# A change to a kernel

A Trainium2 kernel in raw Bass. Each change is traced through the code before it is run; then its result is given, and at the end why.

## The inputs

From the reference program:

~~~python
D_MODEL = 1024
BATCH = 1
SEQ = 256
DEPTH = 2
DEC_BATCH = 8
DEC_SEQ = 1
PAST_LEN = 2048
PAGE_SIZE = 128
MIX_WIDTH = D_MODEL
HG_WIDTH = MIX_WIDTH // 2
HG_HEADS = 4
HG_DK = HG_WIDTH // HG_HEADS
HG_DV = HG_DK
POOL_WIDTH = MIX_WIDTH - HG_WIDTH
POOL_WINDOWS = (2, 4, 8, 16)
POOL_GROUPS = len(POOL_WINDOWS)
POOL_GROUP_W = POOL_WIDTH // POOL_GROUPS
POOL_BUF = max(POOL_WINDOWS) - 1
IN_WIDTH = 4 * HG_WIDTH + POOL_WIDTH
CHUNK = 64
D_FF = 2816
N_EXPERTS = 8
TOP_K = 2
D_FF_E = 1408
N_DENSE = (DEPTH + 1) // 2
N_MOE = DEPTH // 2
EPS = 1e-6
kernel_name = "hgrn2_pool_hybrid_decoder_step"
_drawn_inputs = setup_inputs
def setup_inputs(seed: int = 0) -> dict:
    key = jax.random.key(seed)
    ks = jax.random.split(key, 24)
    f32 = jnp.float32
    def nrm(k, shape, scale):
        return jax.random.normal(k, shape, f32) * scale
    return {
        "x_prompt": nrm(ks[0], (BATCH, SEQ, D_MODEL), 1.0),
        "x_sample": nrm(ks[1], (DEC_BATCH, DEC_SEQ, D_MODEL), 1.0),
        "state_hgrn": nrm(ks[2], (DEPTH, DEC_BATCH, HG_HEADS, HG_DK, HG_DV), 0.5),
        "state_pool": nrm(ks[3], (DEPTH, DEC_BATCH, POOL_BUF, POOL_WIDTH), 1.0),
        "lb_logits": nrm(ks[4], (DEPTH, HG_WIDTH), 0.5),
        "norm_mix": 1.0 + nrm(ks[5], (DEPTH, D_MODEL), 0.02),
        "w_in": nrm(ks[6], (DEPTH, D_MODEL, IN_WIDTH), D_MODEL ** -0.5),
        "w_o": nrm(ks[7], (DEPTH, MIX_WIDTH, D_MODEL), MIX_WIDTH ** -0.5),
        "hg_norm": 1.0 + nrm(ks[8], (DEPTH, HG_WIDTH), 0.02),
        "pool_w": nrm(ks[9], (DEPTH, POOL_GROUPS, POOL_GROUP_W, POOL_GROUP_W), POOL_GROUP_W ** -0.5),
        "pool_scale": 1.0 + nrm(ks[10], (DEPTH, POOL_WIDTH), 0.1),
        "norm_ffn": 1.0 + nrm(ks[11], (DEPTH, D_MODEL), 0.02),
        "ffn_w_gate": nrm(ks[12], (N_DENSE, D_MODEL, D_FF), D_MODEL ** -0.5),
        "ffn_w_up": nrm(ks[13], (N_DENSE, D_MODEL, D_FF), D_MODEL ** -0.5),
        "ffn_w_down": nrm(ks[14], (N_DENSE, D_FF, D_MODEL), D_FF ** -0.5),
        "router": nrm(ks[15], (N_MOE, D_MODEL, N_EXPERTS), D_MODEL ** -0.5),
        "moe_w_gate": nrm(ks[16], (N_MOE, N_EXPERTS, D_MODEL, D_FF_E), D_MODEL ** -0.5),
        "moe_w_up": nrm(ks[17], (N_MOE, N_EXPERTS, D_MODEL, D_FF_E), D_MODEL ** -0.5),
        "moe_w_down": nrm(ks[18], (N_MOE, N_EXPERTS, D_FF_E, D_MODEL), D_FF_E ** -0.5),
        "norm_final": 1.0 + nrm(ks[19], (D_MODEL,), 0.02),
    }
def setup_inputs(seed=0):
    import zlib
    import numpy as np
    out = dict(_drawn_inputs(seed))
    spreads = {}
    factors = {'hg_norm': 4.005, 'norm_final': 8.009, 'norm_ffn': 3.549}
    for name, (base, spread) in spreads.items():
        noise = np.random.default_rng([zlib.crc32(name.encode()), seed]).standard_normal(out[name].shape)
        drawn = base * np.exp(spread * noise) if base else spread * noise
        out[name] = __import__('jax').numpy.asarray(drawn.astype(out[name].dtype))
    for name, factor in factors.items():
        out[name] = (out[name] * factor).astype(out[name].dtype)
    return out
~~~

## The kernel

This version passes the check below. Parts that the changes do not touch are left out, as marked.

~~~python
import concourse.bass as bass
from concourse import mybir
from contextlib import ExitStack
D_MODEL = 1024
SEQ = 256
DEC = 8
DEPTH = 2
T = SEQ + DEC
KT = D_MODEL // 128
HEADS = 4
HG_WIDTH = HEADS * 128
IN_WIDTH = 5 * HG_WIDTH
# ... lines 13 to 16 left out
N_EXPERTS = 8
D_FF_E = 1408
FE = D_FF_E // 128
EPS = 1e-6
CAP = 128
SEG = 128
TOKEN_TILES = ((0, 128), (128, 128), (256, DEC))
LEVELS = (1, 2, 4, 8, 16, 32, 64)
PAD = 16
# ... lines 26 to 33 left out
RING = 4
PASSES = []
# ... lines 36 to 40 left out
PASS = {p[0]: p for p in PASSES}
GROUPS = (0, 1, 3, 2, 4)
IN0 = [PASS["in0"][1], PASS["in1"][1]]
WO0 = [PASS["out0"][1], PASS["out1"][1]]
GU0 = PASS["ffn_up0"][1]
# ... lines 46 to 55 stand in the diff
    i32 = mybir.dt.int32
    ALU = mybir.AluOpType
    ACT = mybir.ActivationFunctionType
    AX = mybir.AxisListType
    ds = bass.ds
    ctx = ExitStack()
    with ctx:
        def sb(name, shape, dt=f32):
            return ctx.enter_context(nc.sbuf_tensor("sb_" + name, shape, dt))
        def sem(name):
            return ctx.enter_context(nc.semaphore(name))
# ... lines 67 to 69 left out
        before = consts[:, C_BEFORE:C_BEFORE + 128]
# ... lines 71 to 86 left out
        w_hi = [sb(f"w_hi{i}", [128, FE, 128], f32r) for i in range(RING)]
        w_lo = [sb(f"w_lo{i}", [128, FE, 128], f32r) for i in range(RING)]
# ... lines 89 to 107 left out
        def at(name, shape, offset, dt=f32):
# ... lines 109 to 123 left out
        up = at("up", [128, 4, PAD + T], 67072)
# ... lines 125 to 149 left out
        packed = at("packed", [128, N_EXPERTS, 2, KT * CAP], 0, f32r)
        slot_hot = at("slot_hot", [128, N_EXPERTS, T], 65536, f32r)
        act_e = at("act_e", [128, D_FF_E], 73984)
# ... lines 153 to 159 stand in the diff
        h_lo = at("h_lo", [128, 3, D_MODEL], 104192, f32r)
        token_hot = at("token_hot", [128, 3, N_EXPERTS, CAP], 91904, f32r)
        greater = at("greater", [128, 3, N_EXPERTS, N_EXPERTS], 41728)
# ... lines 163 to 174 left out
        bank = [ctx.enter_context(nc.psum_tensor(f"bank{i}", [128, 512], f32)) for i in range(8)]
        consts_in = sem("consts_in"); tables_in = sem("tables_in"); vecs_in = sem("vecs_in"); x_in = sem("x_in")
        state_in = sem("state_in"); past_in = sem("past_in"); pool_w_in = sem("pool_w_in")
        raw_full = [sem(f"raw_full{i}") for i in range(RING)]
        hi_done = sem("hi_done"); lo_done = sem("lo_done"); unit_used = sem("unit_used"); bank_read = sem("bank_read")
# ... lines 180 to 203 left out
        placed = sem("placed"); hot = sem("hot"); hot_turned = sem("hot_turned"); hot_copied = sem("hot_copied")
        logits_scaled = sem("logits_scaled"); tokens_turned = sem("tokens_turned"); rstd_turned = sem("rstd_turned")
        head_full = [sem(f"head_full{i}") for i in range(RING)]
        h_turned = sem("h_turned"); h_hi_done = sem("h_hi_done"); h_lo_done = sem("h_lo_done"); h_out = sem("h_out")
# ... lines 208 to 214 stand in the diff
        all_over = sem("all_over"); all_up = sem("all_up"); all_silu = sem("all_silu"); all_act = sem("all_act"); all_down = sem("all_down"); all_added = sem("all_added")
        def unit_source(name, it, s):
            layer = int(name[-1])
            if name[:2] == "in":
                w, col = a["w_in"][layer], ds(GROUPS[it] * 512 + s * 128, 128)
            elif name[:3] == "out":
                w, col = a["w_o"][layer], ds(it * 512 + s * 128, 128)
            elif name[:6] == "ffn_up":
                w, col = (a["ffn_w_gate"], a["ffn_w_up"])[s % 2][0], ds(it * 256 + (s // 2) * 128, 128)
            else:
                half = s % 2
                w, col = a["ffn_w_down"][0, half * D_FF_E:(half + 1) * D_FF_E, :], ds(it * 256 + (s // 2) * 128, 128)
            return w[:, col].rearrange("(k p) n -> p k n", p=128)
        def wait_x(eng, version, kt):
            if version == 0:
                eng.wait_ge(x_loaded, kt + 1)
            elif version in (1, 3):
# ... lines 232 to 234 left out
        TURN = [("gate", 1, k) for k in range(KT)] + [("down", 0, k) for k in range(FE)] + [("up", 1, k) for k in range(KT)]
        SIDE = slice(288, 288 + HEADS * DEC)
        HG_SUMS = ((5, slice(0, HEADS * SEG), slice(0, SEG)), (6, slice(0, HEADS * DEC), slice(SEQ, T)), (4, slice(0, HEADS * SEG), slice(SEG, SEQ)))
        PIECES = ((0, 512), (512, 512), (1024, 384))
# ... lines 239 to 243 left out
        def raw_slot(j, turn):
            return j % RING if turn is None else (j + RING) % RAW_RING
        def wait_raw(eng, j, turn):
            if turn is None:
                eng.wait_ge(head_full[j % RING], 16 * (j // RING + 1))
            else:
                eng.wait_ge(moe_full[raw_slot(j, turn)], 16 * (TURN_UNITS // RAW_RING * turn + j // RAW_RING + 1))
        block = ctx.enter_context(nc.Block())
        @block.sync
        def _(sp):
            sp.dma_start(consts[:, 0:C_BEFORE], a["consts"][:, 0:C_BEFORE]).then_inc(consts_in, 16)
            for row, name, src in ((V_MIX, "norm_mix", "l (k p) -> (l k) p"), (V_FFN, "norm_ffn", "l (k p) -> (l k) p"),
# ... lines 256 to 258 left out
                sp.dma_start(vec_rows[row:row + view.shape[0], :], view).then_inc(vecs_in, 16)
            for name, n0, units, kts in PASSES:
                def load(it, s, check=True):
                    if check:
                        sp.wait_ge(lo_done, n0 + 4 * it + s - 3)
                    sp.dma_start(raw[s][:, 0:kts, :], unit_source(name, it, s)).then_inc(raw_full[s], 16)
# ... lines 265 to 273 left out
                else:
                    with sp.Fori(first, units // RING) as it:
                        for s in range(RING):
                            load(it, s)
                if name == "ffn_up0":
                    sp.wait_ge(state_out, 16)
                    for i in range(4):
                        sp.dma_start(state[:, 2 * i:2 * i + 2, :, :].rearrange("k b h v -> k (b h) v"),
                                     a["state_hgrn"][1, 2 * i:2 * i + 2].rearrange("b h k v -> k (b h) v")).then_inc(state_in, 16)
                    sp.wait_ge(pool_mapped, 4)
                    sp.wait_ge(tail_out, 32)
                    sp.dma_start(pool_w[:, :, :], a["pool_w"][1].rearrange("g c d -> c g d")).then_inc(pool_w_in, 16)
                    sp.dma_start(pool_past[:, :], a["state_pool"][1].rearrange("b r c -> (b r) c")).then_inc(past_in, 16)
            def load_e(j, e, kind, k, turn=None):
                u = j if turn is None else HEAD_UNITS + TURN_UNITS * turn + j
                slot_n = raw_slot(j, turn)
                if turn is None and j < RING:
# ... lines 291 to 297 stand in the diff
                else:
                    sp.wait_ge(moe_lo, u - RAW_RING + 1)
                w = a["moe_w_" + kind][0]
                src = w[ds(e, 1), 128 * k:128 * (k + 1), :].rearrange("a p n -> p (a n)")
                dst = raw_e[slot_n][:, :, :].rearrange("p a b -> p (a b)")[:, 0:src.shape[1]]
# ... lines 303 to 311 stand in the diff
                load_e(j, N_EXPERTS - 1, "down", j, turn=N_EXPERTS - 1)
            sp.wait_ge(scattered, 8)
            sp.wait_ge(route, ROUTED)
            n_rows = sp.value_load(longest_i[0:1, 0:1])
            with sp.If(n_rows > CAP):
                sp.wait_ge(y_lo_done, 2 * N_EXPERTS + 1)
                sp.dma_start(h_all[:, :, :].rearrange("p k t -> p (k t)"), h_saved).then_inc(all_in, 16)
                with sp.Fori(0, N_EXPERTS) as e:
                    with sp.Fori(0, FE) as f:
                        n = e * FE + f
                        sp.wait_ge(all_added, n * KT + KT)
                        for dst, name in ((gate_w_all, "moe_w_gate"), (up_w_all, "moe_w_up")):
                            sp.dma_start(dst[:, :, :], a[name][0][ds(e, 1), :, ds(f * 128, 128)].rearrange("a (k p) n -> p (a k) n", p=128)).then_inc(all_w, 16)
                        sp.dma_start(down_w_all[:, :], a["moe_w_down"][0][ds(e, 1), ds(f * 128, 128), :].rearrange("a p n -> p (a n)")).then_inc(all_w, 16)
            sp.end_ifs()
            for i, (_, rows) in enumerate(TOKEN_TILES):
                sp.wait_ge(y_left, i + 1)
                sp.wait_ge(y_right, i + 1)
                dst = o["y_prompt"][0, 128 * i:128 * (i + 1), :] if i < 2 else o["y_sample"][:, 0, :]
                sp.dma_start(dst, y_rows[0:rows, i, :]).then_inc(y_out, 16)
            sp.wait_ge(y_out, 16 * 3)
        @block.gpsimd
        def _(gp):
# ... lines 335 to 350 left out
            for layer in range(DEPTH):
# ... lines 352 to 354 left out
                gp.wait_ge(unit_used, IN0[L] + 1)
                gp.memset(up[:, :, 0:PAD], 0.0).then_inc(pads_zeroed, 1)
# ... lines 357 to 372 left out
                for j, half in enumerate(LEVELS + (SEG,)):
# ... lines 374 to 381 left out
                    gp.tensor_tensor(d[:, :, 0:width], b[:, :, 0:width],
                                     b[:, :, half - 1:half].broadcast_to([128, n, width]), ALU.subtract).then_inc(diff_done, 1)
# ... lines 384 to 408 left out
                if layer == 0:
                    with gp.Fori(0, FT // 2) as it:
                        for i in range(2):
                            gp.wait_ge(ffn_hi_done, 2 * it + i + 1)
                            at_ft = ds(2 * it + i, 1)
# ... lines 414 to 430 stand in the diff
            for i in range(2):
                act.dma_start(x_rows[:, i, :], a["x_prompt"][0, 128 * i:128 * (i + 1), :]).then_inc(x_in, 16)
# ... lines 433 to 443 left out
            def split(s, k, n, kts, guard=True):
                act.wait_ge(raw_full[s], 16 * (k + 1))
                if guard:
                    act.wait_ge(unit_used, n - 3)
                act.activation(w_hi[s][:, 0:kts, :], raw[s][:, 0:kts, :], ACT.Copy).then_inc(hi_done, 1)
            def weight_pass(name, body, unroll=False, peel=False):
                i = [p[0] for p in PASSES].index(name)
                _, n0, units, kts = PASSES[i]
# ... lines 452 to 480 left out
            def scale_x(version, kt):
# ... lines 482 to 485 left out
                act.activation(tile(act_hi), tile(xT), ACT.Copy, scale=gain).then_inc(norm_hi, 1)
# ... lines 487 to 495 left out
            for layer in range(DEPTH):
# ... lines 497 to 515 left out
                def exp_level(j):
                    half = (LEVELS + (SEG,))[j]
# ... lines 518 to 520 left out
                    act.activation(d[:, :, 0:half], d[:, :, 0:half], ACT.Exp, scale=-1.0).then_inc(diff_exp, 1)
                    act.activation(d[:, :, half:], right[:, :, half:], ACT.Exp).then_inc(diff_exp, 1)
# ... lines 523 to 525 left out
                def put(i):
                    act.wait_ge(scored, 17 * L + i + 1)
                    src = bank[4 + i % 4][:, :].rearrange("p (h t) -> p h t", h=HEADS)
                    if i == 16:
                        act.activation(scores_x[:, :, :], src, ACT.Copy).then_inc(scores_put, 1)
                        return
                    act.wait_ge(scores_taken, 12 * (L + 1))
                    half = LEVELS[i // 2 - 1]
# ... lines 534 to 537 left out
                def square_heads(k, src):
                    act.activation(hgo_sq[:, :, HG_SUMS[k][2]], src, ACT.Square).then_inc(hgo_squared, 1)
                for i in range(2):
                    act.wait_ge(v_turned, 2 * L + i + 1)
                    act.activation(values[:, i, :], bank[i][:, :], ACT.Copy).then_inc(v_copied, 1)
# ... lines 543 to 569 left out
                for h in range(HEADS):
                    act.wait_ge(hgo_scaled, 16 * L + 12 + h + 1)
                    act.activation(mix_hi[:, h, :], hg_tmp[:, h, :], ACT.Copy).then_inc(mix_hi_done, 1)
                for i in range(2):
                    act.wait_ge(kdec_turned, 2 * L + i + 1)
                    act.activation(kdecT[:, i, :], bank[6 + i][:, :], ACT.Copy).then_inc(kdec_copied, 1)
                def copy_final():
                    act.wait_ge(final_state, L + 1)
                    act.activation(new_state[:, :, :], bank[6][:, :].rearrange("p (h v) -> p h v", h=HEADS), ACT.Copy).then_inc(final_copied, 1)
                def copy_tail():
                    act.wait_ge(tail_turned, L + 1)
                    act.activation(pool_tail[:, :], bank[7][0:POOL_BUF + DEC, :], ACT.Copy).then_inc(tail_copied, 1)
# ... lines 582 to 602 left out
                if layer == 0:
                    inverse_root(1, 7)
                    def ffn_step(it, s):
                        if s == 0 and isinstance(it, int) and it == 0:
                            return
                        it, s = (it, s - 1) if s else (it - 1, RING - 1)
                        i = s // 2
                        if s % 2 == 0:
                            act.wait_ge(bank_read, GU0 + 4 * it + s + 1)
                            if not (isinstance(it, int) and it == 0):
                                act.wait_ge(ffn_lo_done, 2 * it + i - 1)
                            act.activation(gate_act[i][:, :], gate_in[i][:, :], ACT.Silu).then_inc(gate_done, 1)
                        else:
                            act.wait_ge(ffn_mult, 2 * it + i + 1)
                            act.activation(ffn_hi[:, ds(2 * it + i, 1), :].rearrange("p a t -> p (a t)"), gate_act[i][:, :], ACT.Copy).then_inc(ffn_hi_done, 1)
                    weight_pass("ffn_up0", ffn_step, peel=True)
                    ffn_step(FT // 2, 0)
                    def down_step(it, s):
                        if s >= 2:
                            scale_x(2, 2 * it + s - 2)
                    weight_pass("ffn_down0", down_step)
            def split_e(j, kts_cols, turn=None):
                u = j if turn is None else HEAD_UNITS + TURN_UNITS * turn + j
                jj = j if turn is None else HEAD_UNITS + j
                wait_raw(act, j, turn)
                if turn is None and j < SPLIT_RING:
                    act.wait_ge(unit_used, LAST_UNIT)
                else:
                    act.wait_ge(moe_used, u - SPLIT_RING + 1)
                act.activation(w_hi[jj % SPLIT_RING][:, 0:kts_cols, :], raw_e[raw_slot(j, turn)][:, 0:kts_cols, :], ACT.Copy).then_inc(moe_hi, 1)
            def round_packed(n):
                q, d = n // 4, n % 4
                act.wait_ge(gathered, n + 1)
                act.activation(packed[:, 2 * q:2 * q + 2, 0, 256 * d:256 * (d + 1)].rearrange("p e (d s) -> p e d s", d=2),
                               bank[gather_bank(n)][:, :].rearrange("p (d e s) -> p e d s", d=2, e=2), ACT.Copy).then_inc(packed_hi, 1)
            split_e(0, FE)
# ... lines 639 to 643 left out
            for i, (_, rows) in enumerate(TOKEN_TILES):
                for c in range(2):
                    act.wait_ge(h_turned, 2 * i + c + 1)
                    act.activation(h_hi[0:rows, i, 512 * c:512 * (c + 1)], bank[(0, 1, 2, 3, 4, 6)[2 * i + c]][0:rows, :], ACT.Copy, scale=rstd_tok[0:rows, i:i + 1]).then_inc(h_hi_done, 1)
# ... lines 648 to 667 stand in the diff
            def round_hidden(e):
                for p, (c0, width) in enumerate(PIECES):
                    act.wait_ge(hid_turned, 3 * e + p + 1)
                    act.activation(hid_hi[:, c0 // 128:(c0 + width) // 128, :], bank[3 + p][:, 0:width].rearrange("p (a b) -> p a b", b=128), ACT.Copy).then_inc(hid_hi_done, 1)
            def round_result(e, u):
                act.wait_ge(moe_used, u)
# ... lines 674 to 697 stand in the diff
                for j, (kind, _, k) in enumerate(TURN):
                    ahead = j + LOAD_AHEAD
                    if ahead < TURN_UNITS:
# ... lines 701 to 717 stand in the diff
            for j in range(LOAD_AHEAD, FE):
                split_e(j, KT, turn=N_EXPERTS - 1)
            round_result(N_EXPERTS - 1, HEAD_UNITS + TURN_UNITS * (N_EXPERTS - 1) + FE)
            act.wait_ge(route, ROUTED)
            n_rows = act.value_load(longest_i[0:1, 0:1])
            with act.If(n_rows > CAP):
                with act.Fori(0, N_EXPERTS * FE) as n:
# ... lines 725 to 738 left out
            for i, (_, rows) in enumerate(TOKEN_TILES):
                act.wait_ge(turned, i + 1)
                act.activation(y_rows[0:rows, i, 0:512], bank[i][0:rows, :], ACT.Copy, scale=rstd_tok[0:rows, i:i + 1]).then_inc(y_left, 1)
        @block.vector
        def _(dve):
# ... lines 744 to 769 left out
            def split(s, n, kts):
                dve.wait_ge(hi_done, n + 1)
                dve.tensor_tensor(w_lo[s][:, 0:kts, :], raw[s][:, 0:kts, :], w_hi[s][:, 0:kts, :].bitcast(f32), ALU.subtract).then_inc(lo_done, 1)
            def weight_pass(name, body, unroll=False):
                i = [p[0] for p in PASSES].index(name)
                _, n0, units, kts = PASSES[i]
# ... lines 776 to 808 left out
            for layer in range(DEPTH):
                L = layer
                def mixer_step(it, s):
# ... lines 812 to 817 left out
                    dve.wait_ge(unit_used, n + 1)
# ... lines 819 to 838 left out
                def side(j):
                    half = (LEVELS + (SEG,))[j]
# ... lines 841 to 850 left out
                    dve.tensor_tensor(z[:, :, :, 0:half], e[:, :, :, 0:half], k[:, :, :, 0:half], ALU.mult).then_inc(sided_done, 1)
                    dve.wait_ge(diff_exp, 16 * L + 2 * j + 2)
                    dve.tensor_tensor(z[:, :, :, half:], e[:, :, :, half:], q[:, :, :, half:], ALU.mult).then_inc(sided_done, 1)
                def take(i):
                    dve.wait_ge(scored, 17 * L + i + 1)
                    src = bank[4 + i % 4][:, :].rearrange("p (h t) -> p h t", h=HEADS)
# ... lines 857 to 861 left out
                    dve.copy_predicated(scores[:, i % 2, :, :], mask.unsqueeze(1).broadcast_to([128, HEADS, SEG]), src).then_inc(scores_taken, 1)
# ... lines 863 to 871 left out
                src, dst = up, win_a
                for j in range(4):
                    back = 1 << j
                    lo = 2 * back - 1
# ... lines 876 to 879 left out
                    dve.tensor_tensor(dst[:, j:, lo:PAD + SEQ], src[:, j:, lo:PAD + SEQ],
                                      src[:, j:, lo - back:PAD + SEQ - back], ALU.add).then_inc(windowed, 1)
                    src, dst = dst, (win_b if dst is win_a else win_a)
# ... lines 883 to 898 left out
                for g in range(4):
                    w = (win_a, win_b)[g % 2]
                    dve.tensor_tensor(w[:, g, PAD + SEQ:], bank[2][:, DEC * g:DEC * (g + 1)], up[:, g, PAD + SEQ:], ALU.add).then_inc(past_added, 1)
# ... lines 902 to 904 left out
                for g in range(4):
                    w = (win_a, win_b)[g % 2]
                    dve.wait_ge(past_added, 4 * L + g + 1)
                    dve.scalar_tensor_tensor(w[:, g, PAD:], w[:, g, PAD:], 1.0 / WINDOWS[g], up[:, g, PAD:], ALU.mult, ALU.subtract).then_inc(pooled, 1)
# ... lines 909 to 924 left out
                def out_step(it, s):
                    kt = 4 * it + s
                    dve.wait_ge(unit_used, WO0[L] + kt + 1)
# ... lines 928 to 933 left out
                if layer == 0:
                    scale_x(1, KT - 1)
                    def ffn_step(it, s):
                        i = s // 2
                        n = GU0 + 4 * it + s
                        dve.wait_ge(unit_used, n + 1)
# ... lines 940 to 947 left out
                    def down_step(it, s):
                        if s % 2:
                            dve.wait_ge(unit_used, DN0 + 4 * it + s + 1)
                            col = xT[:, ds(2 * it + s // 2, 1), :].rearrange("p a t -> p (a t)") if not isinstance(it, int) else xT[:, 2 * it + s // 2, :]
                            dve.tensor_tensor(col, bank[s - 1][:, 0:T], col, ALU.add).then_inc(bank_read, 2)
                        if s >= 2:
                            scale_x(2, 2 * it + s - 2)
                    weight_pass("ffn_down0", down_step)
            scale_m(KT - 1)
            def split_e(j, kts_cols, turn=None):
                u = j if turn is None else HEAD_UNITS + TURN_UNITS * turn + j
                jj = j if turn is None else HEAD_UNITS + j
                dve.wait_ge(moe_hi, u + 1)
                hi, lo = w_hi[jj % SPLIT_RING][:, 0:kts_cols, :], w_lo[jj % SPLIT_RING][:, 0:kts_cols, :]
                dve.tensor_tensor(lo, raw_e[raw_slot(j, turn)][:, 0:kts_cols, :], hi.bitcast(f32), ALU.subtract).then_inc(moe_lo, 1)
            def rest_of_tokens(n):
                i, c = n // 2, n % 2
                rows = TOKEN_TILES[i][1]
                dve.wait_ge(h_hi_done, n + 1)
                dve.scalar_tensor_tensor(h_lo[0:rows, i, 512 * c:512 * (c + 1)], bank[(0, 1, 2, 3, 4, 6)[n]][0:rows, :], rstd_tok[0:rows, i:i + 1],
                                         h_hi[0:rows, i, 512 * c:512 * (c + 1)].bitcast(f32), ALU.mult, ALU.subtract).then_inc(h_lo_done, 1)
            def rest_of_packed(n):
                q, d = n // 4, n % 4
                dve.wait_ge(packed_hi, n + 1)
                view = [packed[:, 2 * q:2 * q + 2, half, 256 * d:256 * (d + 1)].rearrange("p e (d s) -> p e d s", d=2) for half in range(2)]
                dve.tensor_tensor(view[1], bank[gather_bank(n)][:, :].rearrange("p (d e s) -> p e d s", d=2, e=2), view[0].bitcast(f32), ALU.subtract).then_inc(packed_lo, 1)
# ... lines 974 to 1019 left out
            def mark_slots(e0, e1):
                for i, (_, rows) in enumerate(TOKEN_TILES):
                    shape = [rows, e1 - e0, CAP]
# ... lines 1023 to 1033 left out
            step_of(dve.tensor_tensor(gates[:, :, :], first[:, :, :], tops[:, 2, :].unsqueeze(2).broadcast_to(per), ALU.mult), last=False)
            step_of(dve.tensor_tensor(second[:, :, :], second[:, :, :], tops[:, 3, :].unsqueeze(2).broadcast_to(per), ALU.mult))
            step_of(dve.tensor_tensor(gates[:, :, :], gates[:, :, :], second[:, :, :], ALU.add))
            step_of(dve.tensor_reduce(longest[:, :], bank[7][:, 24:32], AX.X, ALU.max))
            step_of(dve.tensor_copy(longest_i[:, :], longest[:, :]), last=False)
# ... lines 1039 to 1049 stand in the diff
                for p, (c0, width) in enumerate(PIECES):
                    dve.wait_ge(gate_silu, 3 * e + p + 1)
                    dve.tensor_tensor(act_e[:, c0:c0 + width], bank[3 + p][:, 0:width], act_e[:, c0:c0 + width], ALU.mult).then_inc(act_done, 1)
            def rest_of_hidden(e):
                for p, (c0, width) in enumerate(PIECES):
# ... lines 1055 to 1057 left out
            def rest_of_result(e):
                for c in range(2):
                    dve.wait_ge(y_hi_done, 2 * e + c + 1)
                    hi, lo = (packed[:, ds(e, 1), half, 512 * c:512 * (c + 1)].rearrange("p a n -> p (a n)") for half in range(2))
                    dve.scalar_tensor_tensor(lo, bank[6 + c][:, :], slot_gate[:, ds(e, 1)], hi.bitcast(f32), ALU.mult, ALU.subtract).then_inc(y_lo_done, 1)
            for j in range(2, HEAD_UNITS + LOAD_AHEAD):
                if j < HEAD_UNITS:
                    split_e(j, FE)
                else:
                    split_e(j - HEAD_UNITS, FE, turn=0)
# ... lines 1068 to 1075 stand in the diff
                    if j == 0:
                        gate_up(e, HEAD_UNITS + TURN_UNITS * e)
                    if ahead < TURN_UNITS:
                        split_e(ahead, FE if TURN[ahead][0] != "down" else KT, turn=e)
                    else:
                        split_e(ahead - TURN_UNITS, KT if last else FE, turn=e + 1)
                    if j == 5:
# ... lines 1083 to 1089 stand in the diff
            rest_of_hidden(N_EXPERTS - 1)
            for j in range(LOAD_AHEAD, FE):
                split_e(j, KT, turn=N_EXPERTS - 1)
# ... lines 1093 to 1097 left out
            with dve.If(n_rows > CAP):
# ... lines 1099 to 1101 left out
                with dve.Fori(0, N_EXPERTS) as e:
                    dve.tensor_copy(over_col[:, :], over[:, :, ds(e, 1)].rearrange("p i a -> p (i a)")).then_inc(all_col, 1)
# ... lines 1104 to 1129 left out
        def _(pe):
# ... lines 1131 to 1146 left out
            def weight_pass(name, hi, lo, part=(0, None), between=None, operand=None):
                _, n0, units, kts = PASS[name]
                halves = 2 if name[:8] == "ffn_down" else 1
                def step(it, first=False):
                    for s in range(RING):
                        n = n0 + 4 * it + s
                        half = s % halves
# ... lines 1154 to 1165 left out
                        mm.then_inc(unit_used, 1)
# ... lines 1167 to 1176 left out
            for layer in range(DEPTH):
# ... lines 1178 to 1319 left out
                for s in range(RING):
                    out_part(s, range(HEADS)).then_inc(unit_used, 1)
# ... lines 1322 to 1339 left out
            for n in range(6):
                i, c = n // 2, n % 2
                t0, rows = TOKEN_TILES[i]
                if n == 0:
                    pe.wait_ge(bank_read, LAST_UNIT)
# ... lines 1345 to 1363 left out
            def gather(n):
                q, d = n // 4, n % 4
                if n >= 6:
                    pe.wait_ge(packed_lo, n - 1)
# ... lines 1368 to 1375 left out
            def turn_hot(e):
                if e >= 2:
                    pe.wait_ge(hot_copied, e - 1)
                for i, (t0, rows) in enumerate(TOKEN_TILES):
                    mm = pe.transpose(bank[3 + (e + 1) % 2][:, t0:t0 + rows], token_hot[0:rows, i, e, :].bitcast(f32), ident[0:rows, 0:rows])
                mm.then_inc(hot_turned, 1)
            pe.wait_ge(hot, 3)
# ... lines 1383 to 1389 stand in the diff
                hi, lo = (t[jj % SPLIT_RING][:, :, :].rearrange("p a b -> p (a b)") for t in (w_hi, w_lo))
# ... lines 1391 to 1397 stand in the diff
                                       stop=(k == last and n == 2))
                mm.then_inc(moe_used, 1)
            def turn_hidden(e):
                for p, (c0, width) in enumerate(PIECES):
                    pe.wait_ge(act_done, 3 * e + 3)
                    for k in range(width // 128):
# ... lines 1404 to 1416 stand in the diff
                    for e in range(N_EXPERTS):
                        for i, (_, rows) in enumerate(TOKEN_TILES):
                            mm = pe.matmul(bank[5][:, e:e + 1], token_hot[0:rows, i, e, :].bitcast(f32), gates[0:rows, i, e:e + 1], start=(i == 0), stop=(i == 2))
                    mm.then_inc(gate_slots, 1)
                if j < N_EXPERTS:
                    turn_hot(j)
# ... lines 1423 to 1442 stand in the diff
                for half in range(2):
                    mm = pe.matmul(bank[kt][:, 0:T], packed[:, e, half, 128 * kt:128 * (kt + 1)], slot_hot[:, e, :],
                                   start=(e == 0 and half == 0), stop=(e == last and half == 1))
                return mm
            pe.wait_ge(gate_silu, 3 * N_EXPERTS)
            pe.wait_ge(y_lo_done, 2 * last + 1)
            for kt in range(3):
                for e in range(last):
                    scatter(e, kt)
            turn_hidden(last)
# ... lines 1453 to 1459 stand in the diff
            pe.wait_ge(y_lo_done, 2 * N_EXPERTS + 1)
            for kt in range(6):
                scatter(last, kt).then_inc(scattered, 1)
            for kt in range(6, KT):
                for e in range(last):
                    scatter(e, kt)
                scatter(last, kt).then_inc(scattered, 1)
            n_rows = pe.value_load(longest_i[0:1, 0:1])
            with pe.If(n_rows > CAP):
                pe.wait_ge(moe_added, KT)
                pe.wait_ge(all_added, KT)
                with pe.Fori(0, N_EXPERTS) as e:
                    pe.wait_ge(all_col, e + 1)
                    for i, (t0, rows) in enumerate(TOKEN_TILES):
# ... lines 1474 to 1517 left out
    for n, half in enumerate(LEVELS):
# ... lines 1519 to 1547 left out
~~~

## The check

Each version is built for the chip and then run in the instruction-level simulator with its race detector on. The run must end, and the outputs must be finite and agree with the reference within bounds. A version can fail by a data race, a semaphore race, a deadlock, NaN or inf, wrong values, a read of memory that it has not written, or a refusal by the build. The simulator fills memory that was never written with NaN and refuses most reads of bytes that still belong to an earlier tile.

## Change 1, to the kernel above

~~~diff
--- before.py
+++ after.py
@@ -46,10 +46,10 @@
 DN0 = PASS["ffn_down0"][1]
 LAST_UNIT = _n
 RAW_RING = 9
-SPLIT_RING = 3
+SPLIT_RING = 4
 HEAD_UNITS = 2 * KT
 TURN_UNITS = 2 * KT + FE
-LOAD_AHEAD = 2
+LOAD_AHEAD = 3
 def build_program(nc, a, o):
     f32 = mybir.dt.float32
     f32r = mybir.dt.float32r
@@ -153,7 +153,6 @@
         hid_hi = at("hid_hi", [128, FE, CAP], 79616, f32r)
         hid_lo = at("hid_lo", [128, FE, CAP], 85248, f32r)
         raw_e = raw + [at(f"raw_e{i}", [128, FE, 128], 90880 + 5632 * i) for i in range(RAW_RING - RING)]
-        x_hi, x_lo = w_hi[3][:, 0:KT, :], w_lo[3][:, 0:KT, :]
         square_m = at("square_m", [128, KT, T], 33280)
         h_hi = at("h_hi", [128, 3, D_MODEL], 79616, f32r)
         scaled_m = at("scaled_m", [128, KT, T], 95744)
@@ -208,7 +207,7 @@
         gathered = sem("gathered"); packed_hi = sem("packed_hi"); packed_lo = sem("packed_lo"); gate_slots = sem("gate_slots")
         moe_full = [sem(f"moe_full{i}") for i in range(RAW_RING)]
         moe_hi = sem("moe_hi"); moe_lo = sem("moe_lo"); moe_used = sem("moe_used")
-        x_hi_set = sem("x_hi_set"); x_lo_set = sem("x_lo_set"); gate_silu = sem("gate_silu"); act_done = sem("act_done")
+        gate_silu = sem("gate_silu"); act_done = sem("act_done")
         hid_turned = sem("hid_turned"); hid_hi_done = sem("hid_hi_done"); hid_lo_done = sem("hid_lo_done")
         y_hi_done = sem("y_hi_done"); y_lo_done = sem("y_lo_done"); scattered = sem("scattered")
         all_in = sem("all_in"); all_w = sem("all_w"); all_spread = sem("all_spread"); all_col = sem("all_col")
@@ -291,7 +290,7 @@
                     sp.wait_ge(lo_done, LAST_UNIT - RING + j + 1)
                 elif turn is None:
                     sp.wait_ge(moe_lo, u - RING + 1)
-                elif isinstance(turn, int) and turn == 0 and j < RAW_RING - RING:
+                elif turn == 0 and j < RAW_RING - RING:
                     sp.wait_ge(packed_lo, 16)
                     sp.wait_ge(tail_out, 64)
                     sp.wait_ge(final_out, 32)
@@ -303,9 +302,7 @@
                 sp.dma_start(dst, src).then_inc((head_full if turn is None else moe_full)[slot_n], 16)
             for j in range(HEAD_UNITS):
                 load_e(j, 0, ("gate", "up")[j // KT], j % KT)
-            for j, (kind, ahead, k) in enumerate(TURN):
-                load_e(j, ahead, kind, k, turn=0)
-            with sp.Fori(1, N_EXPERTS - 1) as e:
+            for e in range(N_EXPERTS - 1):
                 for j, (kind, ahead, k) in enumerate(TURN):
                     load_e(j, e + ahead, kind, k, turn=e)
             for j in range(FE):
@@ -414,17 +411,6 @@
                             gp.tensor_tensor(ffn_lo[:, at_ft, :].rearrange("p a t -> p (a t)"), gate_act[i][:, :],
                                              ffn_hi[:, at_ft, :].rearrange("p a t -> p (a t)").bitcast(f32), ALU.subtract).then_inc(ffn_lo_done, 1)
                     square_x(2, square)
-            def set_x_lo(e, c, u):
-                gp.wait_ge(packed_lo, 4 if isinstance(e, int) and e < 2 else 16)
-                gp.wait_ge(moe_used, u)
-                gp.wait_ge(x_lo_set, 2)
-                src = packed[:, ds(e, 1), 1, 512 * c:512 * (c + 1)].rearrange("p a n -> p (a n)")
-                gp.tensor_copy(x_lo[:, 4 * c:4 * (c + 1), :].rearrange("p a b -> p (a b)"), src).then_inc(x_lo_set, 1)
-            set_x_lo(1, 0, HEAD_UNITS - 4)
-            with gp.Fori(0, N_EXPERTS - 2) as e:
-                set_x_lo(e + 1, 1, HEAD_UNITS + TURN_UNITS * e)
-                set_x_lo(e + 2, 0, HEAD_UNITS + TURN_UNITS * (e + 1) - 4)
-            set_x_lo(N_EXPERTS - 1, 1, HEAD_UNITS + TURN_UNITS * (N_EXPERTS - 2))
             gp.wait_ge(shift_out, 16)
         @block.scalar
         def _(act):
@@ -648,20 +634,9 @@
             act.wait_ge(route, GAP)
             act.activation(tops[:, 1, :], tops[:, 1, :], ACT.Exp).then_inc(route_exp, 1)
             act.wait_ge(state_out, 32)
-            def set_x_hi(e, c, u):
-                if u is None:
-                    act.wait_ge(packed_hi, 2 * c + 2)
-                else:
-                    act.wait_ge(packed_lo, 4 if isinstance(e, int) and e < 2 else 16)
-                if u is None:
-                    act.wait_ge(unit_used, LAST_UNIT)
-                else:
-                    act.wait_ge(moe_used, u)
-                src = packed[:, ds(e, 1), 0, 512 * c:512 * (c + 1)].rearrange("p a n -> p (a n)")
-                act.activation(x_hi[:, 4 * c:4 * (c + 1), :].rearrange("p a b -> p (a b)"), src, ACT.Copy).then_inc(x_hi_set, 1)
             def silu_gate(e, u):
                 act.wait_ge(moe_used, u)
-                if not isinstance(e, int) or e:
+                if e:
                     act.wait_ge(hid_turned, 3 * e)
                 for p, (c0, width) in enumerate(PIECES):
                     act.activation(act_e[:, c0:c0 + width], bank[p][:, 0:width], ACT.Silu).then_inc(gate_silu, 1)
@@ -674,24 +649,21 @@
                 for c in range(2):
                     act.activation(packed[:, ds(e, 1), 0, 512 * c:512 * (c + 1)].rearrange("p a n -> p (a n)"), bank[6 + c][:, :], ACT.Copy,
                                    scale=slot_gate[:, ds(e, 1)]).then_inc(y_hi_done, 1)
-            for c in range(2):
-                round_packed(2 * c)
-                round_packed(2 * c + 1)
-                set_x_hi(0, c, None)
+            for n in range(4):
+                round_packed(n)
             for j in range(2, HEAD_UNITS + LOAD_AHEAD):
                 if j < HEAD_UNITS:
                     split_e(j, FE)
                 else:
                     split_e(j - HEAD_UNITS, FE, turn=0)
-                if 0 <= j - 3 < N_EXPERTS:
-                    act.wait_ge(hot_turned, j - 2)
-                    act.activation(slot_hot[:, j - 3, :], bank[3 + j % 2][:, 0:T], ACT.Copy).then_inc(hot_copied, 1)
-                if 0 <= j - 3 < 12:
-                    round_packed(4 + j - 3)
-                if j == KT + LOAD_AHEAD:
+                at = j - LOAD_AHEAD
+                if 0 <= at < N_EXPERTS:
+                    act.wait_ge(hot_turned, at + 1)
+                    act.activation(slot_hot[:, at, :], bank[3 + (at + 1) % 2][:, 0:T], ACT.Copy).then_inc(hot_copied, 1)
+                if 0 <= at < 12:
+                    round_packed(4 + at)
+                if at == KT:
                     silu_gate(0, KT)
-                if j == HEAD_UNITS - 4 + SPLIT_RING - 1:
-                    set_x_hi(1, 0, HEAD_UNITS - 4)
             act.wait_ge(y_lo_done, 1)
             def turn_e(e, last):
                 base = HEAD_UNITS + TURN_UNITS * e
@@ -701,17 +673,13 @@
                         split_e(ahead, FE if TURN[ahead][0] != "down" else KT, turn=e)
                     else:
                         split_e(ahead - TURN_UNITS, KT if last else FE, turn=e + 1)
-                    if j == 0:
-                        set_x_hi(e + 1, 1, base)
                     if j == 5:
                         round_hidden(e)
                     if j == KT + 1:
                         silu_gate(e + 1, base + KT)
                     if j == KT + FE + 1:
                         round_result(e, base + KT + FE)
-                    if j == TURN_UNITS - 3 and not last:
-                        set_x_hi(e + 2, 0, base + TURN_UNITS - 4)
-            with act.Fori(0, N_EXPERTS - 2) as e:
+            for e in range(N_EXPERTS - 2):
                 turn_e(e, False)
             turn_e(N_EXPERTS - 2, True)
             round_hidden(N_EXPERTS - 1)
@@ -1039,11 +1007,8 @@
             step_of(dve.scalar_tensor_tensor(over[:, :, :], slot[:, :, :], float(CAP), gates[:, :, :], ALU.is_ge, ALU.mult))
             assert steps[0] == ROUTED, steps[0]
             dve.wait_ge(unit_used, LAST_UNIT)
-            for c in range(2):
-                rest_of_packed(2 * c)
-                rest_of_packed(2 * c + 1)
-                dve.wait_ge(packed_lo, 2 * c + 2)
-                dve.tensor_copy(x_lo[:, 4 * c:4 * (c + 1), :].rearrange("p a b -> p (a b)"), packed[:, 0, 1, 512 * c:512 * (c + 1)]).then_inc(x_lo_set, 1)
+            for n in range(4):
+                rest_of_packed(n)
             split_e(1, FE)
             def gate_up(e, u):
                 dve.wait_ge(moe_used, u)
@@ -1068,8 +1033,8 @@
                 if j == 3:
                     dve.wait_ge(gate_slots, 1)
                     dve.tensor_copy(slot_gate[:, :], bank[5][:, 0:N_EXPERTS]).then_inc(y_lo_done, 1)
-                if 0 <= j - 3 < 12:
-                    rest_of_packed(4 + j - 3)
+                if 0 <= j - LOAD_AHEAD < 12:
+                    rest_of_packed(4 + j - LOAD_AHEAD)
             def turn_e(e, last):
                 for j in range(TURN_UNITS):
                     ahead = j + LOAD_AHEAD
@@ -1083,7 +1048,7 @@
                         rest_of_hidden(e)
                     if j == KT + FE + 1:
                         rest_of_result(e)
-            with dve.Fori(0, N_EXPERTS - 2) as e:
+            for e in range(N_EXPERTS - 2):
                 turn_e(e, False)
             turn_e(N_EXPERTS - 2, True)
             gate_up(N_EXPERTS - 1, HEAD_UNITS + TURN_UNITS * (N_EXPERTS - 1))
@@ -1383,7 +1348,7 @@
             pe.wait_ge(h_lo_done, 6)
             for n in range(4):
                 gather(n)
-            def unit_e(kind, k, j, turn=None):
+            def unit_e(kind, k, j, e, turn=None):
                 u = j if turn is None else HEAD_UNITS + TURN_UNITS * turn + j
                 jj = j if turn is None else HEAD_UNITS + j
                 pe.wait_ge(moe_lo, u + 1)
@@ -1391,7 +1356,8 @@
                 if kind == "down":
                     s_hi, s_lo, last, first_bank, pieces = hid_hi[:, k, :], hid_lo[:, k, :], FE - 1, 6, ((0, 512), (512, 512))
                 else:
-                    s_hi, s_lo, last, first_bank, pieces = x_hi[:, k, :], x_lo[:, k, :], KT - 1, 0 if kind == "gate" else 3, PIECES
+                    s_hi, s_lo = (packed[:, e, half, CAP * k:CAP * (k + 1)] for half in range(2))
+                    last, first_bank, pieces = KT - 1, 0 if kind == "gate" else 3, PIECES
                 for n, (s, w) in enumerate(((s_hi, hi), (s_hi, lo), (s_lo, hi))):
                     for p, (c0, width) in enumerate(pieces):
                         mm = pe.matmul(bank[first_bank + p][:, 0:width], s, w[:, c0:c0 + width], start=(k == 0 and n == 0),
@@ -1404,13 +1370,11 @@
                         mm = pe.transpose(bank[3 + p][:, 128 * k:128 * (k + 1)], act_e[:, c0 + 128 * k:c0 + 128 * (k + 1)], ident)
                     mm.then_inc(hid_turned, 1)
             pe.wait_ge(packed_lo, 4)
-            pe.wait_ge(x_hi_set, 2)
-            pe.wait_ge(x_lo_set, 2)
             for j in range(HEAD_UNITS):
                 if j == KT:
                     pe.wait_ge(hot_copied, N_EXPERTS)
                     pe.wait_ge(y_lo_done, 1)
-                unit_e(("gate", "up")[j // KT], j % KT, j)
+                unit_e(("gate", "up")[j // KT], j % KT, j, 0)
                 if j == 0:
                     pe.wait_ge(hot, 6)
                     pe.wait_ge(route, ROUTED)
@@ -1423,20 +1387,17 @@
                 if j < 12:
                     gather(4 + j)
             def turn_e(e):
-                for j, (kind, _, k) in enumerate(TURN):
+                for j, (kind, ahead, k) in enumerate(TURN):
                     if kind == "gate" and k == 0:
                         pe.wait_ge(gate_silu, 3 * e + 3)
-                        for ready in (x_hi_set, x_lo_set):
-                            pe.wait_ge(ready, 2 * e + 3)
+                        pe.wait_ge(packed_lo, 16)
                     if kind == "gate" and k == KT // 2:
                         turn_hidden(e)
-                        for ready in (x_hi_set, x_lo_set):
-                            pe.wait_ge(ready, 2 * e + 4)
                     if kind == "down" and k == 0:
                         pe.wait_ge(hid_lo_done, 3 * e + 3)
                         pe.wait_ge(y_lo_done, 2 * e + 1)
-                    unit_e(kind, k, j, turn=e)
-            with pe.Fori(0, N_EXPERTS - 1) as e:
+                    unit_e(kind, k, j, e + ahead, turn=e)
+            for e in range(N_EXPERTS - 1):
                 turn_e(e)
             last = N_EXPERTS - 1
             def scatter(e, kt):
@@ -1453,7 +1414,7 @@
             for j in range(FE):
                 if j % 4 == 0:
                     pe.wait_ge(hid_lo_done, 3 * last + j // 4 + 1)
-                unit_e("down", j, j, turn=last)
+                unit_e("down", j, j, last, turn=last)
             for kt in range(3, 6):
                 for e in range(last):
                     scatter(e, kt)
~~~

### Trace

1. The diff, hunk by hunk:
   - constants: `SPLIT_RING` 3→4 (slots of `w_hi`/`w_lo`), `LOAD_AHEAD` 2→3.
   - allocation: the `x_hi`, `x_lo` aliases of `w_hi[3]`, `w_lo[3]` go.
   - semaphores: `x_hi_set`, `x_lo_set` go.
   - sync: `load_e` test becomes `turn == 0`; turns are a Python loop.
   - gpsimd: `set_x_lo` copies go.
   - scalar: `set_x_hi` goes; the head loop uses `at = j - LOAD_AHEAD`; turns are unrolled.
   - vector: x_lo copies go; `rest_of_packed(4 + j - LOAD_AHEAD)`; turns are unrolled.
   - tensor: `unit_e` takes `e`, reads `packed[:, e, half, ...]`, waits `packed_lo` 16; turns are unrolled.

2. Sizes and operands. `w_hi` and `w_lo` are already allocated with `for i in range(RING)`, RING = 4, so slot 3 exists and there is no growth. The new stationary operand `packed[:, e, half, CAP * k:CAP * (k + 1)]` is [128, 128] f32r in SBUF, unit step, 128 columns. The scatter already passes the same kind of slice. A legal operand.

3. Who writes `packed` before the new reads? `round_packed(n)` and `rest_of_packed(n)` write experts 2q, 2q+1, columns 256d to 256d+255. n = 0..3 cover all 1024 columns of experts 0 and 1, both halves. The tensor engine waits `packed_lo` 4 before head unit 0, and each `packed_lo` follows its `packed_hi` through `dve.wait_ge(packed_hi, n + 1)`. Head units read expert 0. Turn e reads e + 1 after `packed_lo` 16. The vector loop runs `rest_of_packed(4)` to `(15)` at j = 3..14, giving 16. Closed.

4. Does a result overwrite x too early? `round_result(e, base + KT + FE)` waits until down of e is complete. Gate and up of e were in turn e - 1 (or the head), smaller unit numbers. `rest_of_result` follows `y_hi_done`. Closed by `act.wait_ge(moe_used, u)`.

5. Head loop on scalar. Old `bank[3 + j % 2]` with expert j - 3; new `bank[3 + (at + 1) % 2]` with at = j - 3. j = 3: bank 4 both ways; `turn_hot(0)` writes bank 3 + 1 = 4. j = 10: expert 7, bank 3; `turn_hot(7)` writes 3 + 8 % 2 = 3. `silu_gate(0, KT)` now at j = 11, where `split_e(11)` has waited `moe_used` 8, which is what the silu needs. The name `at` becomes local to the scalar function; no printed line there calls the allocator `at(...)`, and some lines are left out, so nothing rests on that.

6. Can the longer lead deadlock? At scalar step j of a turn, the split of base + j + 3 waits `moe_used` >= base + j + 3 - 3 = base + j. The tensor engine reaches that using splits up to base + j - 1, already issued.
   - `round_hidden(e)` at j = 5 needs `turn_hidden(e)`, issued before unit base + 4. Units through base + 8 have been split by then.
   - `silu_gate(e + 1, base + 8)` at j = 9 and `round_result` at j = 20 (base + 19) need units already split.
   - The loader's `packed_lo` 16 for turn 0, j < 5, is met at vector step 14, which uses head units only (loaded earlier).
   No cycle.

7. Raw ring. `raw_slot` is (j + 4) % 9 in a turn. TURN_UNITS = 16 + 11 = 27 and 27 % 9 = 0, so the slot continues over turns. The load waits `moe_lo` >= u - 8, the subtraction of unit u - 9. Closed.

8. Split ring: does the slot also continue over turns? The slot on scalar, vector and tensor is `jj % SPLIT_RING`, with `jj = HEAD_UNITS + j`, which restarts each turn. The wait uses the global number: `act.wait_ge(moe_used, u - SPLIT_RING + 1)`, u = 16 + 27·turn + j. The two agree only where 27 is a multiple of the ring. With 3 it was: 27 % 3 = 0. With 4, 27 % 4 = 3.
   - Head: j = 3, slot 3, waits LAST_UNIT. j = 4, slot 0, waits `moe_used` 1, unit 0 done. j = 15, slot 3, waits 12, unit 11 done.
   - Turn 0, j = 0: u = 16, slot 0, previous unit 12, waits 13. Right.
   - Turn 0, middle, j = 13: u = 29, slot 1, previous unit 25, waits 26. Right.
   - Turn 0, end: j = 23, 24, 25, 26 are units 39, 40, 41, 42 in slots 39 % 4 = 3, 0, 1, 2.
   - Turn 1, j = 0: u = 43, slot 16 % 4 = 0. The last user is unit 40. The wait is `moe_used` >= 40, which shows units 0..39 complete, not unit 40, whose completion makes 41.
   - Turn 1, j = 1: u = 44, slot 1, last user 41, waits 41, needs 42. j = 2: u = 45, slot 2, last user 42, waits 42, needs 43. j = 3: u = 46, slot 3, last user 39, waits 43. Right again.

9. Does something else order those writes behind the reads? The split of unit 43 is issued by scalar at turn 0, j = 24 (ahead = 27, `split_e(0, FE, turn=1)`). Earlier scalar waits reach `round_result(0, 35)` and the splits' own waits, at most 39 before this one. `wait_raw` follows the load, which needs `moe_lo` >= 35, a vector count. `moe_lo` says nothing of the tensor engine finishing unit 40. So scalar writes `w_hi[0]` for unit 43 with only `moe_used` 40, while the tensor engine starts unit 40, whose matmuls read `w_hi[0]` in the (s_hi, hi) and (s_lo, hi) parts.

10. The low half: the vector split of 43 waits only `moe_hi` >= 44, then writes `w_lo[0]`, read by unit 40's (s_hi, lo) matmuls. Same gap. Every later boundary repeats it: turn 2 j = 0 is u = 70 in slot 0, last used by turn 1 j = 24 (u = 67), with a wait for 67 where 68 is needed.

11. Is the overlap merely possible in timing? The missing order holds on any schedule, as no semaphore links completion of unit 40 to the write for unit 43. Engines have independent instruction streams and order across them comes only from semaphores (the Trainium skill, "Trainium Architecture — The Big Picture"). The wait of 40 is met just when unit 40 begins. Values could also be wrong there, since unit 40 might multiply by unit 43's weights, but the access itself is unordered first.

12. Weighing. The `packed` reads, banks and counts of steps 3 to 7 close, and no deadlock is found. The fault is the reuse of the split ring at the turn boundary: slot index restarted per turn, 27 not divisible by 4, wait one unit short. It should be met first at the end of turn 0 as a race on `w_hi[0]` between scalar's write and the tensor engine's read. Wrong values would be a consequence. The forecast is a data race.

Verdict before the run: it fails with a data race (chance of passing: 3 in 100).

### Result

The version failed with a data race.

~~~text
RaceCondition: Single-core race (core 0)
WRITE(sb_w_hi0) without proper synchronization with prior op READ(sb_w_hi0) which is DVE instruction #561, but this WRITE is only synchronized with DVE instructions through #558.
Prior Instruction I-3819 : DVE TensorTensor wait:S[moe_hi]>=41 out=[dt.float32r@sb_w_lo0_set:[[1408, 128], [1, 1408]]] in=[dt.float32@sb_raw1_set:[[1408, 128], [1, 1408]], dt.float32@sb_w_hi0_set:[[1408, 128], [1, 1408]]] op=AluOpType.subtract  update:S[moe_lo]++1
Current Instruction I-2108 : ACT Activation wait:S[moe_used]>=40 out=[dt.float32r@sb_w_hi0_set:[[1408, 128], [1, 1408]]] in=[dt.float32@at_raw_e0_95_set:[[1408, 128], [1, 1408]], 0, 1, 0] func=ActivationFunctionType.Copy  update:S[moe_hi]++1
~~~

## Trying a fix

Step 8 found this fault. The message's write is the scalar split of unit 43 into `w_hi0`, waiting `moe_used` 40; the read is the vector split of unit 40, waiting `moe_hi` 41. It shows step 8's unprotected slot through the vector reader, before the tensor reader forecast there.

~~~diff
--- before.py
+++ after.py
@@ -610,5 +610,5 @@
             def split_e(j, kts_cols, turn=None):
                 u = j if turn is None else HEAD_UNITS + TURN_UNITS * turn + j
-                jj = j if turn is None else HEAD_UNITS + j
+                jj = u
                 wait_raw(act, j, turn)
                 if turn is None and j < SPLIT_RING:
@@ -925,5 +925,5 @@
             def split_e(j, kts_cols, turn=None):
                 u = j if turn is None else HEAD_UNITS + TURN_UNITS * turn + j
-                jj = j if turn is None else HEAD_UNITS + j
+                jj = u
                 dve.wait_ge(moe_hi, u + 1)
                 hi, lo = w_hi[jj % SPLIT_RING][:, 0:kts_cols, :], w_lo[jj % SPLIT_RING][:, 0:kts_cols, :]
@@ -1351,5 +1351,5 @@
             def unit_e(kind, k, j, e, turn=None):
                 u = j if turn is None else HEAD_UNITS + TURN_UNITS * turn + j
-                jj = j if turn is None else HEAD_UNITS + j
+                jj = u
                 pe.wait_ge(moe_lo, u + 1)
                 hi, lo = (t[jj % SPLIT_RING][:, :, :].rearrange("p a b -> p (a b)") for t in (w_hi, w_lo))
~~~

All three engines now take the slot from the global unit, so unit 43 uses slot 3 after unit 39, exactly what `moe_used` 40 covers. That completion also implies the vector split of unit 39, since the tensor engine waited for its `moe_lo`. The unrolled turns make `u` an integer, no count changes and no space is added. A fault in left-out lines, hidden until now, is the remaining risk; passing is likely. Chance of passing: 88 in 100.

The patched version passed the check.

The pass confirms the order for the checker; the patched version was not run on a chip. The patch cures the fault on scalar, vector and tensor together, keeps `SPLIT_RING` 4 and `LOAD_AHEAD` 3 and adds no wait. No hunk was tested alone. In the cause, "the tensor reader forecast there" is false: step 8 names no reader, and steps 9 and 12 name the tensor engine. `jj` is now only another name for `u`.

## Why change 1 failed

The wait before a slot is written again has to cover the last unit that used the slot. The wait `u - SPLIT_RING + 1` covers unit `u - SPLIT_RING` and those before it. With an index that restarts each turn, that unit is the slot's last user at every turn boundary only if `TURN_UNITS` = 27 is a multiple of the ring. In the first kernel 27 % 3 = 0 protected these lines. This rule is arithmetic in the code. A chip is exposed too (not run): the Trainium skill's "Trainium Architecture — The Big Picture" calls unsynchronised concurrent access to one memory a real hazard.

The trace in hindsight. The forecast of a data race was right. Step 8 decided it and holds. Step 12 is false in which race is met first, "between scalar's write and the tensor engine's read": the message names the vector engine's read of the high half in its subtraction, a reader the trace never listed. The tensor engine's read is unordered against that write as well, as step 9 says. Step 11 is false in "met just when unit 40 begins": the count 40 comes when unit 39 completes, and unit 40 also needs `moe_lo` 41. The `w_lo` overlap of step 10 has the same cause and is gone in the patched version. That version's pass also settles for the checker the `packed` reads, the deadlock question and the name `at`, which step 5 left open on unprinted lines.

To carry over. When a ring's depth changes, check at each turn boundary that the reuse wait covers the slot's last user. Counting the index and the wait from one number does this; if the index restarts per turn and the wait is the global unit less the depth, the turn length must be a multiple of the new depth, or the wait must be made to cover the later unit. List every engine that reads the slot, including the one computing the remainder.
